# A change to a kernel

A Trainium2 kernel in raw Bass. Each change is traced through the code before it is run; then its result is given, and at the end why.

## The inputs

From the reference program:

~~~python
D_MODEL = 1024
BATCH = 1
SEQ = 128
DEPTH = 1
DEC_BATCH = 1
DEC_SEQ = 128
PAST_LEN = 128
GRID_W = 64
D_S5 = 768
S5_H = 16
N_S5_GROUPS = D_S5 // S5_H
S5_STATE = 64
D_FNET = D_MODEL - D_S5
N_FNET_GROUPS = 4
FNET_GW = D_FNET // N_FNET_GROUPS
N_EXPERTS = 32
TOP_K = 4
D_FF = D_MODEL
SWIGLU_LIMIT = 7.0
SWIGLU_ALPHA = 1.702
RMS_EPS = 1e-6
DT_MIN = 1e-3
DT_MAX = 1e-1
POS_TEMP = 10000.0
kernel_name = 'hymba_s5_fnet_moe_diffusion_step'
_drawn_inputs = setup_inputs
def setup_inputs(seed: int = 0) -> dict:
    key = jax.random.key(seed)
    ks = jax.random.split(key, 32)
    f32 = jnp.float32
    def nrm(k, shape, scale):
        return scale * jax.random.normal(k, shape, f32)
    G, P, H, E, D = N_S5_GROUPS, S5_STATE, S5_H, N_EXPERTS, D_MODEL
    lam_im = jnp.broadcast_to(jnp.pi * jnp.arange(P, dtype=f32), (DEPTH, 2, G, P)) + nrm(ks[7], (DEPTH, 2, G, P), 0.01)
    return {
        'x_prompt': nrm(ks[0], (BATCH, SEQ, D), 1.0),
        'x_sample': nrm(ks[1], (DEC_BATCH, DEC_SEQ, D), 1.0),
        'c': nrm(ks[2], (DEC_BATCH, D), 1.0),
        'state_s5_re': nrm(ks[3], (DEC_BATCH, DEPTH, 2, G, P), 0.3),
        'state_s5_im': nrm(ks[4], (DEC_BATCH, DEPTH, 2, G, P), 0.3),
        'c_ctx': nrm(ks[5], (D,), 1.0),
        'w_ada': nrm(ks[6], (DEPTH, D, 6 * D), D ** -0.5),
        'b_ada': nrm(ks[8], (DEPTH, 6 * D), 0.01),
        'norm1_g': 1.0 + nrm(ks[9], (DEPTH, D), 0.02),
        'w_in': nrm(ks[10], (DEPTH, D, D), D ** -0.5),
        's5_lam_re': -0.5 + nrm(ks[11], (DEPTH, 2, G, P), 0.01),
        's5_lam_im': lam_im,
        's5_log_dt': jax.random.uniform(ks[12], (DEPTH, 2, G), f32, math.log(DT_MIN), math.log(DT_MAX)),
        's5_b_re': nrm(ks[13], (DEPTH, 2, G, P, H), (2 * H) ** -0.5),
        's5_b_im': nrm(ks[14], (DEPTH, 2, G, P, H), (2 * H) ** -0.5),
        's5_c_re': nrm(ks[15], (DEPTH, 2, G, H, P), (2 * P) ** -0.5),
        's5_c_im': nrm(ks[16], (DEPTH, 2, G, H, P), (2 * P) ** -0.5),
        's5_d': nrm(ks[17], (DEPTH, D_S5), 1.0),
        's5_w_glu': nrm(ks[18], (DEPTH, D_S5, D_S5), D_S5 ** -0.5),
        'w_fnet': nrm(ks[19], (DEPTH, N_FNET_GROUPS, FNET_GW, FNET_GW), FNET_GW ** -0.5),
        'w_out': nrm(ks[20], (DEPTH, D, D), D ** -0.5),
        'norm2_g': 1.0 + nrm(ks[21], (DEPTH, D), 0.02),
        'w_router': nrm(ks[22], (DEPTH, D, E), D ** -0.5),
        'b_router': nrm(ks[23], (DEPTH, E), 0.01),
        'w_gate': nrm(ks[24], (DEPTH, E, D, D_FF), D ** -0.5),
        'b_gate': nrm(ks[25], (DEPTH, E, D_FF), 0.01),
        'w_up': nrm(ks[26], (DEPTH, E, D, D_FF), D ** -0.5),
        'b_up': nrm(ks[27], (DEPTH, E, D_FF), 0.01),
        'w_down': nrm(ks[28], (DEPTH, E, D_FF, D), D_FF ** -0.5),
        'b_down': nrm(ks[29], (DEPTH, E, D), 0.01),
        'norm_f_g': 1.0 + nrm(ks[30], (D,), 0.02),
    }
def setup_inputs(seed=0):
    import zlib
    import numpy as np
    out = dict(_drawn_inputs(seed))
    spreads = {}
    factors = {'s5_lam_re': 3.835,
     'b_router': 3.139,
     'b_gate': 8.0,
     'b_up': 8.0,
     'b_down': 8.0,
     'norm_f_g': 2.764}
    for name, (base, spread) in spreads.items():
        noise = np.random.default_rng([zlib.crc32(name.encode()), seed]).standard_normal(out[name].shape)
        drawn = base * np.exp(spread * noise) if base else spread * noise
        out[name] = __import__('jax').numpy.asarray(drawn.astype(out[name].dtype))
    for name, factor in factors.items():
        out[name] = (out[name] * factor).astype(out[name].dtype)
    return out
~~~

## The kernel

This version passes the check below. Parts that the changes do not touch are left out, as marked.

~~~python
import math
from contextlib import ExitStack
import numpy as np
import concourse.bass as bass
from concourse import mybir
F32 = mybir.dt.float32
BF16 = mybir.dt.bfloat16
I32 = mybir.dt.int32
ALU = mybir.AluOpType
ACT = mybir.ActivationFunctionType
AX = mybir.AxisListType
P = 128
D = 1024
L = 128
KD = D // P
CH = 4
NC = L // CH
G = 48
NP = G // 2
HS = 16
ST = 64
DS5 = G * HS
NCT = DS5 // P
TC = 2 * NC
NE = 32
SL_ = 32
NR = NE + 4 * 2 * L // SL_
NRT = NR + 1
HALF = 512
QU = D // 4
MODW = 256
EPS = 1e-6
TWO_PI = 2.0 * math.pi
# ... lines 34 to 36 left out
ROUND_MAGIC = 1.5 * 2.0 ** 23
NSLOT = 12
SCRATCH = 1024
_C = {}
# ... lines 41 to 45 left out
CW = _w
def constant_tile(w_fnet):
    t = np.zeros((P, CW), np.float32)
    def put(name, a):
        t[:a.shape[0], _C[name][0]:_C[name][0] + a.shape[1]] = a
    put("ident", np.eye(P))
    put("ones", np.ones((P, P)))
    ssel = np.zeros((P, P))
    tok_stream = (np.arange(P) // NC) % 2
    for q in range(4):
        for s in range(2):
            ssel[32 * q + s] = tok_stream == s
    put("ssel", ssel)
    put("triu", np.triu(np.ones((P, P)), 1))
    r = np.arange(P)
    tt = CH * (r % NC) + r // NC
    ang = 2 * np.pi * np.outer(tt, tt) / L
    norm = 1.0 / np.sqrt(L * 64.0)
    put("cosL", np.cos(ang) * norm)
    put("sinL", np.sin(ang) * norm)
    ca = 2 * np.pi * np.outer(np.arange(64), np.arange(64)) / 64
    put("ccbd", np.kron(np.eye(2), np.cos(ca)))
    put("nscbd", -np.kron(np.eye(2), np.sin(ca)))
    put("iota", np.tile(np.arange(256.0), (P, 1)))
    put("eye", np.tile(np.eye(NE), (4, 1)))
    wf = np.zeros((P, 2, P), np.float32)
    for g in range(4):
        o = 64 * (g % 2)
        wf[o:o + 64, g // 2, o:o + 64] = w_fnet[0, g]
    put("wfbd", wf.reshape(P, 2 * P))
    return t
def position_table():
    t = np.arange(L)
    q = D // 4
    omega = (np.float32(1.0) / np.float32(10000.0) ** (np.arange(q, dtype=np.float32) / np.float32(q))).astype(np.float32)
    def emb(p):
        a = p.astype(np.float32)[:, None] * omega[None]
        return np.concatenate([np.sin(a), np.cos(a)], -1)
    lat = np.concatenate([emb(t // 64), emb(t % 64)], -1).astype(np.float32)
    return token_rows(np.zeros((L, D), np.float32), lat)
def token_rows(ctx, lat):
    a = np.stack([ctx, lat]).reshape(2, NC, 2, 2, D)
    return a.transpose(3, 0, 1, 2, 4).reshape(P, 2 * D)
def channel_rows(w):
    return w.reshape(3, 8, 2, HS, -1).transpose(0, 2, 1, 3, 4).reshape(DS5, -1)
def by_partition(w, tiles):
    return w.reshape(tiles, P, -1).transpose(1, 0, 2).reshape(P, -1)
def laid_out(x):
    dp = lambda a: a[0, 0].transpose(0, 2, 1).reshape(P, G) if a.ndim == 5 else a[0].transpose(0, 2, 1).reshape(P, G)
    log_dt = np.repeat(x['s5_log_dt'][0][:, None, :], ST, axis=1).reshape(P, G)
    cond = np.stack([x['c_ctx'], x['c'][0]]).reshape(2, KD, P).transpose(2, 0, 1).reshape(P, 2 * KD)
    params = np.concatenate([dp(x['s5_lam_re']), dp(x['s5_lam_im']), dp(x['state_s5_re']), dp(x['state_s5_im']),
                             log_dt, cond], axis=1)
    b = np.stack([x['s5_b_re'][0], x['s5_b_im'][0]])
    bt = b.transpose(1, 3, 0, 2, 4).reshape(P, 2 * G * HS)
    c = np.stack([x['s5_c_re'][0], x['s5_c_im'][0]])
    ct = c.transpose(1, 4, 0, 2, 3).reshape(P, 2 * G * HS)
    rows = np.concatenate([x['b_ada'][0].reshape(6, 4, MODW), x['norm1_g'][0].reshape(1, 4, MODW),
                           x['norm2_g'][0].reshape(1, 4, MODW)]).transpose(1, 0, 2).reshape(4, 8 * MODW)
    skip = np.zeros((2, HS, NP, HS), np.float32)
    for h in range(HS):
        skip[:, h, :, h] = x['s5_d'][0].reshape(NP, 2, HS)[:, :, h].T
    w_ada = x['w_ada'][0].reshape(2, 4, P, 6, D).transpose(3, 0, 2, 1, 4).reshape(6, 2, P, 4 * D)
    w_glu = channel_rows(channel_rows(x['s5_w_glu'][0]).T).T
    w_out = np.concatenate([channel_rows(x['w_out'][0][:DS5]), x['w_out'][0][DS5:]])
    biases = np.concatenate([x['b_gate'][0], x['b_up'][0], x['b_down'][0]], axis=1)
    down = x['w_down'].reshape(1, NE, 4, P, 2, D).transpose(0, 1, 3, 2, 4, 5).reshape(1, NE, D, D)
    return [("constants", constant_tile(x['w_fnet'])), ("positions", position_table()),
            ("tokens", token_rows(x['x_prompt'][0], x['x_sample'][0])), ("params", params), ("b", bt), ("c", ct),
            ("rows", rows), ("skip", skip.reshape(2, HS, NP * HS)), ("w_ada", w_ada), ("w_in5", by_partition(x['w_in'][0][:, :DS5], KD)),
            ("w_inf", by_partition(x['w_in'][0][:, DS5:], KD)),
            ("w_glu", by_partition(w_glu, NCT)), ("w_out", by_partition(w_out, KD)),
            ("biases", np.tile(biases, (3, 1))), ("w_router", by_partition(x['w_router'][0], KD)),
            ("b_router", x['b_router']), ("w_gate", x['w_gate']), ("w_up", x['w_up']), ("w_down", down),
            ("norm_f_g", x['norm_f_g'])]
def build(nc, cst_d, pos_d, x_d, params_d, b_d, c_d, rows_d, skip_d, w_ada, w_in5, w_inf, w_glu, w_out, biases, w_router,
          b_router, w_gate, w_up, w_down, norm_f_g, y_prompt, y_sample, new_re, new_im):
    ctx = ExitStack()
    with ctx:
        BASE = 128 + SCRATCH
        SLOT = 4 * D * 4
        RING = BASE
        A_OFF = RING + 3 * SLOT
        B_OFF = A_OFF + 25344
        C_OFF = B_OFF + 24576
        W_OFF = C_OFF + 24576
        D_OFF = W_OFF + 18432
        U_OFF = D_OFF + 30720
        X_OFF = RING + 11 * SLOT
        HT_OFF = X_OFF + 8192
        F_OFF = RING + NSLOT * SLOT
        def at(name, off, shape, dt=F32):
            n = int(np.prod(shape[1:])) * (2 if dt == BF16 else 4)
            assert off + n <= 229344, name
            return nc.alloc_sbuf_tensor_at(name, shape, dt, offset=off)
        ring = [at(f"ring{i}", RING + i * SLOT, [P, 4, D]) for i in range(NSLOT)]
        HOME = (((9, 10), (5, 6), (3, 4)), ((7, 8), (1, 2), (11, 0)))
        pairs = {a: at(f"pair{a}", RING + a * SLOT, [P, KD, D]) for a in (1, 3, 5, 7, 9)}
        spare = at("spare", D_OFF, [P, 4, D])
        gm = at("gm", A_OFF, [P, 2, G, CH, HS])
        SL = at("SL", A_OFF, [P, NC + 1, 2, 2 * G])
        prod = at("prod", B_OFF, [P, G, CH, HS])
        pos = at("pos", B_OFF + 12288, [P, 2, D])
        h_tok = at("h_tok", B_OFF + 12288, [P, 2, D])
        uc = at("uc", B_OFF + 12288, [64, G, CH, HS])
        KK = at("KK", B_OFF, [P, 5, NP, HS])
        ufT = at("ufT", B_OFF + 7680, [P, 2, 2, L])
        Zs = at("Zs", B_OFF + 9728, [P, 2, 2, 256])
        braw = at("braw", B_OFF, [96, 3, D])
        T = at("T", B_OFF + 13824, [P, CH, NP, HS])
        Zg = at("Zg", B_OFF + 13824, [P, 3, CH, 8 * HS])
        zT = at("zT", A_OFF, [P, NCT, 256])
        GT = at("GT", C_OFF, [P, 2, NP, P])
        SC = at("SC", C_OFF, [P, 2, 2, NP, 2 * NC])
        w5 = at("w5", RING, [P, KD, DS5])
        wfn = at("wfn", RING + KD * DS5 * 4, [P, KD, D - DS5])
        rb = at("rb", RING, [P, 3, D])
        h_mid = at("h_mid", RING + 12288, [P, D])
        bb = at("bb", W_OFF, [P, 2, G, 3, HS])
        wglu = at("wglu", W_OFF, [P, NCT, DS5])
        ca = at("ca", D_OFF, [P, 2, 5, G, HS])
        wout = at("wout", RING + SLOT, [P, KD, D])
        U = at("U", U_OFF, [P, NP, TC])
        scan_p = at("scan_p", U_OFF + 6144, [P, 2, 2 * G])
        x_tok = at("x_tok", X_OFF, [P, 2, D])
        sc = at("sc", HT_OFF, [P, 16, G])
        Ap = at("Ap", HT_OFF + 3072, [P, 2, 5, G])
        P4 = at("P4", HT_OFF + 4992, [P, 2, CH, G])
        hT = at("hT", HT_OFF, [P, KD, 256])
        ycT = at("ycT", HT_OFF, [P, KD, 256])
        PT = at("PT", F_OFF, [P, 256])
        Fj = at("Fj", F_OFF + 1024, [P, 2, CH, G])
        Aj = at("Aj", F_OFF + 2560, [P, 2, CH, G])
        a4c = at("a4c", F_OFF + 4096, [P, 2, 2, 2 * G])
        scan_w = at("scan_w", F_OFF + 5632, [P, 2, 2, 2 * G])
        modT1 = at("modT1", F_OFF, [P, 2, KD, 2])
        h2 = at("h2", F_OFF, [P, 2, D])
        Bt = at("Bt", F_OFF + 8192, [P, 2, G, HS])
        bias3 = at("bias3", F_OFF + 8192, [96, 3, D], BF16)
        CO = F_OFF + 8192 + 6144
        cst = at("cst", CO, [P, CW])
        CB = CO + _C["triu"][0] * 4
        otmp = at("otmp", CO + _C["ccbd"][0] * 4, [P, HALF])
        selT = at("selT", CB, [P, 2 * P])
        Xs = at("Xs", CB + 1024, [P, QU])
        XT = at("XT", CB + 2048, [P, 2, P])
# ... lines 192 to 194 left out
        MD = CO + CW * 4
# ... lines 196 to 207 left out
        GA = MD + 6 * MODW * 4
# ... lines 209 to 228 left out
        END = RING + HOME[0][0][0] * SLOT
        x_end = at("x_end", END, [P, 2, D])
        g2s = at("g2s", END + 8192, [P, D])
        gfs = at("gfs", END + 12288, [P, D])
        yo = at("yo", RING + SLOT, [P, 2, D])
        sq_end = at("sq_end", RING + SLOT + 8192, [P, D])
        def C(name, rows=slice(None)):
            a, b = _C[name]
            return cst[rows, a:b]
        ps = ctx.enter_context(nc.psum_tensor("ps", [P, 8, HALF], F32))
        x_dram = nc.dram_tensor("x_between", [P, 2 * D], F32, kind="Internal").ap()
        mods_dram = nc.dram_tensor("mod_rows_kept", [2, 4, D], F32, kind="Internal").ap()
        S = {}
        def sem(name):
            if name not in S:
                S[name] = ctx.enter_context(nc.semaphore(name))
            return S[name]
        N_T = 10
        NB = 5
        STAGES = (("m12", 1), ("hT", 4), ("gt0", (6, 0)), ("m1T", (7,)), ("u0", (0, 1)), ("gt0b", (2, 3, 4, 5)), ("gt1", 6),
# ... lines 249 to 252 left out
        for n_, k_ in STAGES:
            first[n_] = len(bank_of)
            for i_ in range(k_ if isinstance(k_, int) else len(k_)):
                b_ = len(bank_of) % NB if isinstance(k_, int) else k_[i_]
                bank_of.append(b_)
                turn_of.append(uses[b_])
                uses[b_] += 1
        bank_full = sem("bank_full")
        bank_drained = [sem(f"bank_drained{b}") for b in range(8)]
        def bank(stage, i=0):
            return ps[:, bank_of[first[stage] + i], :]
        def claim(pe, stage, i=0):
            n = first[stage] + i
            if turn_of[n]:
                pe.wait_ge(bank_drained[bank_of[n]], turn_of[n])
            return bank(stage, i)
        def filled(eng, stage, i=0):
            eng.wait_ge(bank_full, first[stage] + i + 1)
            return bank(stage, i)
        def drained(ins, stage, i=0):
            ins.then_inc(bank_drained[bank_of[first[stage] + i]], 1)
        def emptied(eng, stage, i=0):
            n = first[stage] + i
            eng.wait_ge(bank_drained[bank_of[n]], turn_of[n] + 1)
        OUT = [[ps[:, dq, tau * QU:(tau + 1) * QU] for dq in range(4)] for tau in range(2)]
        pG, pU, pX, pY = (ps[:, b, 0:QU] for b in (4, 5, 6, 7))
        pA, pS, pT = (ps[:, b, QU:2 * QU] for b in (4, 5, 6))
        SPARE = 3
        EARLY = (((1, 0), 0), ((1, 1), 1), ((0, 0), 2), ((0, 1), SPARE), ((2, 0), 2), ((2, 1), 0), ((3, 0), 2), ((3, 1), 0),
                 ((4, 0), 2), ((4, 1), 1), ((5, 0), 0), ((5, 1), 2))
        early_home, early_turn, seen = {}, {}, [0] * 4
        for u_, h_ in EARLY:
            early_home[u_], early_turn[u_] = h_, seen[h_]
            seen[h_] += 1
        early_in = [sem(f"early_in{i}") for i in range(4)]
        early_used = [sem(f"early_used{i}") for i in range(4)]
        def early_tile(unit):
            h = early_home[unit]
            return spare if h == SPARE else ring[h]
        def early_wait(eng, unit):
            eng.wait_ge(early_in[early_home[unit]], 16 * (early_turn[unit] + 1))
            return early_tile(unit)
        def mod_bank(j):
            b, col = ((5, 0), (7, 0), (6, 0), (6, 1), (7, 0), (5, 0))[j]
            return ps[:, b, col * MODW:(col + 1) * MODW]
        block = ctx.enter_context(nc.Block())
        def tok_rows(j, s):
            b = (j % 2) * 64 + s * 32
            return slice(b, b + 32), j // 2
        def store_tokens(eng, j):
            for s, t in ((0, y_prompt), (1, y_sample)):
                rows, tau = tok_rows(j, s)
                eng.dma_start(t[0].rearrange("(c j) d -> j c d", j=CH)[j], yo[rows, tau, :]).then_inc(sem("y_out"), 16)
        W3 = (w_gate, w_up, w_down)
        UNITS = ("gate", "up", "down", "down_end")
        unit_in = [[sem(f"{turn}_expert_{u}_in") for u in UNITS] for turn in ("even", "odd")]
        unit_used = [sem(f"expert_{u}_used") for u in UNITS]
        def apart(turn, m):
            a, b = HOME[turn][m]
            return b != a + 1
        def tile_of(turn, m, k):
            a, b = HOME[turn][m]
            return (ring[a] if k < 4 else ring[b])[:, k % 4] if apart(turn, m) else pairs[a][:, k]
        def whole(w):
            return w.rearrange("(p k) c -> p (k c)", k=KD)
        def half(w, b):
            return w.rearrange("(p b k) c -> b p (k c)", p=P, b=2)[b]
        def lags(eng, g2, jj, i, n, x, m, signal):
            if n:
                r0 = 64 * g2
                eng.dma_start(T[r0 + 16 * jj:r0 + 16 * jj + 16, i:i + n, :, :].rearrange("p i k h -> p (i k h)"),
                              KK[r0 + 16 * x:r0 + 16 * x + 16, m:m + n, :, :].rearrange("p m k h -> p (m k h)"))\
                    .then_inc(sem(signal), 16)
        @block.sync
        def _(sp):
            def load(dst, src, s):
                sp.dma_start(dst, src).then_inc(sem(s), 16)
            def early(unit):
                h, turn = early_home[unit], early_turn[unit]
                if turn:
                    sp.wait_ge(early_used[h], turn)
                sp.dma_start(early_tile(unit)[:, :, :].rearrange("p k c -> p (k c)"), w_ada[unit[0], unit[1]])\
                    .then_inc(early_in[h], 16)
            load(PT[:, :], params_d, "params_in")
            load(cst[:, :], cst_d, "cst_in")
            early((1, 0))
            load(x_tok[:, :, :].rearrange("p t d -> p (t d)"), x_d, "x_in")
            early((1, 1))
            load(pos[:, :, :].rearrange("p t d -> p (t d)"), pos_d, "pos_in")
            load(Bt[:, :, :, :].rearrange("p r g h -> p (r g h)"), b_d, "b_in")
            sp.wait_ge(sem("cleared"), 4)
            for s in range(2):
                load(mod[s:P:32, :], rows_d[:, 0:6 * MODW], "rows_in")
                load(gains[s:P:32, :, :].rearrange("q n i -> q (n i)"), rows_d[:, 6 * MODW:8 * MODW], "rows_in")
            early((0, 0))
            early((0, 1))
            for h in range(2):
                sp.wait_ge(early_used[h], 1)
                load(w5[:, 4 * h:4 * h + 4, :].rearrange("p k c -> p (k c)"), w_in5[:, 4 * h * DS5:4 * (h + 1) * DS5], f"w5_in{h}")
            load(wfn[:, :, :].rearrange("p k c -> p (k c)"), w_inf, "wfn_in")
            for g2 in range(2):
                r0 = 64 * g2 + 32
                load(skip[r0:r0 + 16, :, :].rearrange("p k h -> p (k h)"), skip_d[g2], "skip_in")
            load(wrt[:, :, :].rearrange("p k e -> p (k e)"), w_router, "route_in")
            sp.wait_ge(early_used[SPARE], 1)
            for r in range(2):
                load(ca[:, r, 0, :, :].rearrange("p g h -> p (g h)"), c_d[:, r * G * HS:(r + 1) * G * HS], "c_in")
            early((2, 0))
            sp.wait_ge(bank_full, first["u1"] + 2)
            for unit in ((2, 1), (3, 0), (3, 1), (4, 0)):
                early(unit)
            sp.wait_ge(bank_full, first["uf"] + 1)
            for unit in ((4, 1), (5, 0), (5, 1)):
                early(unit)
            sp.wait_ge(sem("KK_ready"), 4)
            for jj in range(CH):
                lags(sp, 1, jj, 0, jj, 1, 5 - jj, "T_in")
                lags(sp, 1, jj, jj + 1, CH - 1 - jj, 0, 1, "T_in")
            sp.wait_ge(sem("skip_added"), 2)
            for jj in range(CH):
                lags(sp, 1, jj, jj, 1, 2, 0, "T_in")
            load(wglu[:, :, :].rearrange("p k c -> p (k c)"), w_glu, "wglu_in")
            sp.wait_ge(bank_full, first["yf"] + 1)
            load(brt[:, :], b_router, "route_in")
            sp.wait_ge(sem("T_in"), 16 * N_T)
            sp.wait_ge(sem("T_half_in"), 16 * N_T)
            load(braw[:, :, :].rearrange("p n d -> p (n d)"), biases, "braw_in")
            for i in (1, 2):
                sp.wait_ge(early_used[i], seen[i])
            load(wout[:, :, :].rearrange("p k c -> p (k c)"), w_out, "wout_in")
            def prefetch(e, m):
                load_matrix(W3[m][0, e], e, m)
            def load_matrix(w, turn, m):
                a, b = HOME[turn][m]
                sp.dma_start(pairs[a][:, :, :].rearrange("p k c -> p (k c)"), whole(w)).then_inc(unit_in[turn][m], 16)
            def load_half(w, turn, b):
                sp.dma_start(ring[HOME[turn][2][b]][:, :, :].rearrange("p k c -> p (k c)"), half(w, b))\
                    .then_inc(unit_in[turn][2 + b], 16)
            sp.wait_ge(sem("mod_sums"), 4)
            sp.wait_ge(sem("gs2_ready"), 1)
            for s in range(2):
                load(mods_dram[s].rearrange("j (q i) -> q j i", q=4),
                     mod[s:P:32, 2 * MODW:6 * MODW].rearrange("q (j i) -> q j i", j=4), "mods_out")
            sp.wait_ge(early_used[0], seen[0])
            sp.wait_ge(sem("mods_out"), 16 * 2)
            for b in range(4):
                load(rb[32 * b:32 * b + 32, :, :].rearrange("p n d -> p (n d)"),
                     mods_dram[b % 2:b % 2 + 1, 0:3, :].rearrange("s j d -> s (j d)").broadcast_to([32, 3 * D]), "rb_in")
            sp.wait_ge(bank_full, first["y"] + 3)
            prefetch(0, 0)
            sp.wait_ge(sem("bias_ready"), 1)
            sp.wait_ge(bank_full, first["zT"] + 3)
            prefetch(0, 1)
            sp.wait_ge(sem("yc_ready"), 3)
            prefetch(0, 2)
            prefetch(1, 0)
            sp.wait_ge(sem("x2_ready"), 2)
            load(x_dram[:, 0:D], x_tok[:, 0, :], "kept")
            sp.wait_ge(bank_full, first["o3"] + 1)
            prefetch(1, 1)
            sp.wait_ge(sem("x2_ready"), 4)
            load(x_dram[:, D:2 * D], x_tok[:, 1, :], "kept")
            sp.wait_ge(sem("kept"), 16 * 2)
            sp.wait_ge(bank_full, first["lg1"] + 1)
            sp.wait_ge(sem("h2_ready"), 4)
            load_half(w_down[0, 1], 1, 0)
            load_half(w_down[0, 1], 1, 1)
            def rounds_before(e):
                return sp.value_load(tbl[0:1, bass.ds(e + 2 * NRT, 1)], min_val=1, max_val=NR)
            sp.wait_ge(sem("tables"), 1)
            with sp.Fori(1, NE // 2) as pair:
                for turn in range(2):
                    e = 2 * pair + turn
                    done = rounds_before(e - 1)
                    for m in range(2):
                        sp.wait_ge(unit_used[m], done)
                        load_matrix(W3[m][0, bass.ds(e, 1)].rearrange("e f c -> (e f) c"), turn, m)
                    down = w_down[0, bass.ds(e, 1)].rearrange("e f c -> (e f) c")
                    if turn == 0:
                        sp.wait_ge(unit_used[3], done)
                        load_matrix(down, turn, 2)
                    else:
                        for b in range(2):
                            sp.wait_ge(unit_used[2 + b], done)
                            load_half(down, turn, b)
            done = rounds_before(NE - 1)
            sp.wait_ge(unit_used[0], done)
            for b in range(4):
                load(g2s[32 * b:32 * b + 32, :], mods_dram[b % 2:b % 2 + 1, 3, :].broadcast_to([32, D]), "gate2_back")
            load(x_end[:, :, :].rearrange("p t d -> p (t d)"), x_dram, "x_back")
            load(gfs[:, :], norm_f_g.rearrange("(a d) -> a d", a=1).broadcast_to([P, D]), "gainf_back")
            sp.wait_ge(sem("y_ready"), 1)
            for j in (0, 1):
                store_tokens(sp, j)
            sp.wait_ge(sem("y_out"), 16 * 8)
        def loc_out(copy, b, i, d):
            kb, r, g2 = i // 4, i // 2 % 2, i % 2
            at0, rows = g2 * G + 16 * kb, slice(64 * d, 64 * d + 64)
            chunks = b[rows].rearrange("p (c x) -> p c x", x=16)
            return copy(SL[rows, 1:NC + 1, r, at0:at0 + 16], chunks[:, ::-1, :] if d else chunks)
        def uc_out(copy, b, tau, n, jj):
            return copy(uc[:, 24 * n:24 * n + 24, 2 * tau + jj, :],
                        b[64 * jj:64 * jj + 64, 0:384].rearrange("p (g h) -> p g h", h=HS))
        def zt_out(copy, b, kb):
            return copy(zT[:, 2 * kb:2 * kb + 2, :].rearrange("p g (j x) -> p j g x", j=CH),
                        b.rearrange("p (j g x) -> p j g x", j=CH, g=2))
        def one_stream(a, s):
            return a.rearrange("p (a s c) -> p a s c", s=2, c=NC)[:, :, s, :]
        def state_rows(copy, t, d):
            rows = slice(64 * d, 64 * d + 64)
            chunks = slice(NC - 1 - t, NC - 5 - t if t < NC - 4 else None, -1) if d else slice(t, t + 4)
            return copy(SC[rows, :, :, :, :].rearrange("p r g k (s c) -> p (r g k s) c", c=NC)[:, :, chunks],
                        SL[rows, t:t + 4, :, :].rearrange("p t r x -> p (r x) t"))
        @block.gpsimd
        def _(pool):
            pool.memset(mod[:, :], 0.0).then_inc(sem("cleared"), 1)
            pool.memset(gains[:, :, :], 0.0).then_inc(sem("cleared"), 1)
            pool.memset(cs[:, :], 0.0).then_inc(sem("cleared"), 1)
            pool.memset(bb[:, :, :, :, :], 0.0).then_inc(sem("cleared"), 1)
            pool.wait_ge(sem("skip_in"), 32)
            pool.wait_ge(sem("KK_ready"), 4)
            for g2 in range(2):
                r0 = 64 * g2 + 32
                pool.tensor_tensor(KK[r0:r0 + 16, 0, :, :], KK[r0:r0 + 16, 0, :, :], skip[r0:r0 + 16, :, :], ALU.add)\
                    .then_inc(sem("skip_added"), 1)
            for jj in range(CH):
                lags(pool, 0, jj, 0, jj, 1, 5 - jj, "T_half_in")
# ... lines 480 to 504 left out
        def _(pe):
            ident = C("ident")
            def tr(out, src):
                k = src.shape[0]
                return pe.transpose(out, src, ident[0:k, 0:k])
            def full(ins):
                ins.then_inc(bank_full, 1)
# ... lines 512 to 531 left out
            def gt_bank(r, stage, i, at):
                b = claim(pe, stage, i)
                for n in range(4):
                    k = 4 * at + n
                    ins = tr(b[:, n * P:(n + 1) * P], gm[:, r, 2 * k:2 * k + 2, :, :].rearrange("p g j h -> p (g j h)"))
                full(ins)
            def turn_rows(b, j):
                for k in range(2):
                    c0 = j * MODW + k * P
                    ins = tr(b[:, k * P:(k + 1) * P], mod[:, c0:c0 + P])
                return ins
# ... lines 543 to 569 left out
            def project(n):
                for tau in range(2):
                    b = claim(pe, f"u{n}", tau)
                    for k in range(KD):
                        if n == 0 and tau == 0:
                            if k % 4 == 0:
                                pe.wait_ge(sem(f"w5_in{k // 4}"), 16)
                            pe.wait_ge((sem("hT_act"), sem("hT_dve"))[k // 2 % 2], 2 * (k % 2 + 1) + 4 * (k // 4))
                        ins = pe.matmul(b[:, 0:384], hT[:, k, tau * P:(tau + 1) * P], w5[:, k, n * 384:(n + 1) * 384],
                                        start=(k == 0), stop=(k == KD - 1))
                    full(ins)
# ... lines 581 to 711 left out
            def project_out(b, tau, dh, ks, first_k, last_k):
                for k in ks:
                    ins = pe.matmul(b, ycT[:, k, tau * P:(tau + 1) * P], wout[:, k, dh * HALF:(dh + 1) * HALF],
                                    start=(k == first_k), stop=(k == last_k), skip_group_check=True)
                return ins
            def turn_x2(b, tau, i):
                for n in range(4):
                    kt = 4 * i + n
                    ins = tr(b[:, n * P:(n + 1) * P], x_tok[:, tau, kt * P:(kt + 1) * P])
                full(ins)
            def logits(b, tau, i):
                for k in range(4 * i, 4 * i + 4):
                    ins = pe.matmul(b[:, 0:2 * NE], hT[:, k, tau * P:(tau + 1) * P], wrs[:, k, :, :],
                                    start=(k == 0), stop=(k == KD - 1))
                return ins
# ... lines 727 to 757 left out
            def gather(r):
                pe.wait_ge(sem("sel_ready"), r + 1)
                for tau in range(2):
                    for dq in range(4):
                        ins = pe.matmul(pX[32 * dq:32 * dq + 32, :], sel[:, tau, :],
                                        h2[:, tau, dq * QU:(dq + 1) * QU], start=(tau == 0), stop=(tau == 1),
                                        skip_group_check=True)
                ins.then_inc(sem("gathered"), 1)
            def turn_x(r):
                pe.wait_ge(sem("Xs_ready"), r + 1)
                for n in range(2):
                    ins = tr(pT[:, n * P:(n + 1) * P], Xs[:, n::2])
                ins.then_inc(sem("X_turned"), 1)
            pe.wait_ge(sem("mask_ready"), 1)
            b = claim(pe, "rk")
            for tau in range(2):
                ins = pe.matmul(b[0:NE, 64:65], gt[:, tau, :], C("ones")[:, 0:1], start=(tau == 0), stop=(tau == 1))
            pe.matmul(b[:, 0:NE], C("triu"), gt[:, 0, :], start=True, stop=True)
            pe.matmul(b[:, NE:2 * NE], C("ones"), gt[:, 0, :], start=True, stop=False)
            ins = pe.matmul(b[:, NE:2 * NE], C("triu"), gt[:, 1, :], start=False, stop=True)
            full(ins)
            pe.wait_ge(sem("rounds_ready"), 1)
            b = claim(pe, "cu")
            full(pe.matmul(b[0:NE, 0:1], C("triu", slice(0, NE))[:, 0:NE], cnt[:, 1:2], start=True, stop=True))
            pe.wait_ge(sem("h2_ready"), 4)
            gather(0)
            pe.wait_ge(sem("cmp_ready"), 1)
            b = claim(pe, "tb")
            pe.matmul(b[0:1, 0:NRT], C("ones", slice(0, NE))[:, 0:1], cmp[:, 0:NRT], start=True, stop=True)
            pe.matmul(b[0:1, NRT:2 * NRT], cnt[:, 1:2], cmp[:, 0:NRT], start=True, stop=True)
            pe.matmul(b[0:1, 2 * NRT + NE:2 * NRT + NE + 1], cnt[:, 1:2], C("ones", slice(0, NE))[:, 0:1], start=True, stop=True)
            full(pe.matmul(b[0:1, 2 * NRT:2 * NRT + NE], cnt[:, 1:2], C("triu", slice(0, NE))[:, 0:NE],
                           start=True, stop=True))
            turn_x(0)
            pe.wait_ge(sem("tables"), 1)
            total = pe.value_load(tbl[0:1, 2 * NRT + NE:2 * NRT + NE + 1], min_val=NE, max_val=NR)
            def scatter(r):
                pe.wait_ge(sem("ys_ready"), r + 2)
                pe.wait_ge(sem("selT_ready"), r + 2)
                for tau in range(2):
                    for dq in range(4):
                        rows = slice(32 * dq, 32 * dq + 32)
                        ins = pe.matmul(OUT[tau][dq], selT[rows, tau * P:(tau + 1) * P], ys[rows, :],
                                        start=False, stop=False, skip_group_check=True)
                ins.then_inc(sem("scattered"), 1)
            def expert_round(R, pair, turn):
                pe.wait_ge(sem("XT_ready"), R + 1)
                pe.wait_ge(sem("selb_ready"), R + 1)
                for m, out in ((0, pG), (1, pU)):
                    if m == 1:
                        pe.wait_ge(sem("selT_ready"), R + 1)
                    for fq in range(4):
                        pe.matmul(out[32 * fq:32 * fq + 32, :], selb[:, :], bias3[:, m, fq * QU:(fq + 1) * QU],
                                  start=True, stop=False, skip_group_check=True)
                    for k in range(KD):
                        if k == 0:
                            pe.wait_ge(unit_in[turn][m], 16 * pair + 16)
                        for fq in range(4):
                            ins = pe.matmul(out[32 * fq:32 * fq + 32, :], XT[:, k % 2, (k // 2) * 32:(k // 2) * 32 + 32],
                                            tile_of(turn, m, k)[:, fq * QU:(fq + 1) * QU], start=False,
                                            stop=(k == KD - 1), skip_group_check=True)
                    ins.then_inc(unit_used[m], 1)
                    if m == 0:
                        gather(R + 1)
                scatter(R - 1)
                for dq in range(4):
                    ins = pe.matmul(pY[32 * dq:32 * dq + 32, :], selb[:, :], bias3[:, 2, dq * QU:(dq + 1) * QU],
                                    start=True, stop=False, skip_group_check=True)
                ins.then_inc(sem("selb_free"), 1)
                pe.wait_ge(sem("act_ready"), R + 1)
                for n in range(2):
                    ins = tr(pA[:, n * P:(n + 1) * P], acts[:, n::2])
                ins.then_inc(sem("act_turned"), 1)
                turn_x(R + 1)
                pe.wait_ge(sem("selw_ready"), R + 1)
                for tau in range(2):
                    ins = tr(pS[:, tau * P:(tau + 1) * P], selw[:, tau, :, :].rearrange("p a b -> p (a b)"))
                ins.then_inc(sem("sel_turned"), 1)
                pe.wait_ge(sem("actT_ready"), R + 1)
                for k in range(KD):
                    if k == 0 or k == 4 and apart(turn, 2):
                        pe.wait_ge(unit_in[turn][2 + k // 4], 16 * pair + 16)
                    for dq in range(4):
                        ins = pe.matmul(pY[32 * dq:32 * dq + 32, :], actT[:, k % 2, (k // 2) * 32:(k // 2) * 32 + 32],
                                        tile_of(turn, 2, k)[:, dq * QU:(dq + 1) * QU], start=False, stop=(k == KD - 1),
                                        skip_group_check=True)
                    if k % 4 == 3:
                        ins.then_inc(unit_used[2 + k // 4], 1)
            for bb_ in range(8):
                if uses[bb_]:
                    pe.wait_ge(bank_drained[bb_], uses[bb_])
            pe.wait_ge(sem("out_cleared"), 4)
            def round_start(e):
                return pe.value_load(tbl[0:1, bass.ds(e + 2 * NRT, 1)], min_val=0, max_val=NR)
            with pe.Fori(0, NE // 2) as pair:
                for turn in range(2):
                    e = 2 * pair + turn
                    with pe.Fori(round_start(e), round_start(e + 1)) as R:
                        expert_round(R, pair, turn)
            scatter(total - 1)
        @block.scalar
        def _(act):
            def copy_signal(dst, src, stage, i, s):
                drained(act.copy(dst, src), stage, i)
                emptied(act, stage, i)
                act.sem_inc(sem(s), 1)
# ... lines 864 to 876 left out
            def per_stream(a):
                return a.rearrange("p (k g) -> p g k", g=2).unsqueeze(3).broadcast_to([P, 2, NP, 2])
            def a4(x, r):
                return a4c[:, x, r, :].rearrange("p (g k s) -> p g k s", g=2, s=2)
# ... lines 881 to 893 left out
            def gt_out(r, stage, i, at):
                b = filled(act, stage, i)
                drained(act.copy(GT[:, r, 4 * at:4 * at + 4, :], b.rearrange("p (k x) -> p k x", x=P)), stage, i)
                emptied(act, stage, i)
                act.sem_inc(sem("GT_ready"), 1)
# ... lines 899 to 910 left out
            def uc_halves(n):
                for tau in range(2):
                    b = filled(act, f"u{n}", tau)
                    uc_out(act.copy, b, tau, n, 0).then_inc(sem("uc_ready"), 1)
                    drained(uc_out(act.copy, b, tau, n, 1), f"u{n}", tau)
                    emptied(act, f"u{n}", tau)
                    act.sem_inc(sem("uc_ready"), 1)
# ... lines 918 to 939 left out
            def mod_sum(j):
                act.wait_ge(sem("mod_filled"), max(j, 3) + 1)
                act.activation(mod[:, j * MODW:(j + 1) * MODW], mod_bank(j), ACT.Identity, bias=1.0 if j == 4 else 0.0)\
                    .then_inc(sem("mod_sums"), 1)
            act.wait_ge(sem("ca_ready"), 1)
# ... lines 945 to 951 left out
            def lay_states(t, halves=(0, 1)):
                act.wait_ge(sem("state"), t + 3)
                for d in halves:
                    state_rows(act.copy, t, d).then_inc(sem("states_laid"), 1)
# ... lines 956 to 1009 left out
            act.wait_ge(sem("fso_ready"), 1)
            for r, t in ((0, new_re), (1, new_im)):
                for g2 in range(2):
                    act.dma_start(t.rearrange("a b d (k g) p -> (a b g) k d p", g=2)[g2],
                                  fso[NP * g2:NP * g2 + NP, r, :].rearrange("k (d p) -> k d p", d=2))\
                        .then_inc(sem("state_out"), 16)
            def norm2(tau):
                act.wait_ge(sem("x2_ready"), 2 * tau + 2)
                act.activation(h2[:, tau, :], x_tok[:, tau, :], ACT.Square, scale=D ** -0.5, accum_out=ss[:, tau:tau + 1])\
                    .then_inc(sem("ss_ready"), 1)
                act.wait_ge(sem("ss_ready"), 3 + tau)
                act.activation(ss[:, 4 + tau:5 + tau], ss[:, tau:tau + 1], ACT.Sqrt, bias=EPS).then_inc(sem("rms_ready"), 1)
            def scale_row(tau):
                act.wait_ge(sem("hg_ready"), tau + 1)
                act.wait_ge(sem("rs_ready"), tau + 2)
                act.mul(h_mid[:, :], h_mid[:, :], ss[:, 6 + tau:7 + tau]).then_inc(sem("hr_ready"), 1)
# ... lines 1026 to 1039 left out
            def empty_x(r):
                act.wait_ge(sem("gathered"), r + 1)
                act.copy(Xs[:, :], pX).then_inc(sem("Xs_ready"), 1)
# ... lines 1043 to 1045 left out
            with act.Fori(0, total) as R:
# ... lines 1047 to 1050 left out
                act.copy(selT[:, :], pS).then_inc(sem("selT_ready"), 1)
                act.wait_ge(unit_used[3], R + 1)
                act.copy(ys[:, :], pY).then_inc(sem("ys_ready"), 1)
            act.activation(ss[:, 2:3], ss[:, 6:7], ACT.Sqrt)
# ... lines 1055 to 1066 left out
        def _(dve):
            n_ = [0]
            def link(ins):
                n_[0] += 1
                ins.then_inc(sem("dve_chain"), 1)
                dve.wait_ge(sem("dve_chain"), n_[0])
            def tt(o, a, b_, op):
                link(dve.tensor_tensor(o, a, b_, op))
# ... lines 1075 to 1105 left out
            A = lambda r, m: Ap[:, r, m, :]
            tt(A(0, 1), v(4), v(9), ALU.mult)
            tt(A(1, 1), v(4), v(8), ALU.mult)
            def cmul(ore, oim, ar, ai, br, bi, t):
                tt(ore, ar, br, ALU.mult)
                tt(t, ai, bi, ALU.mult)
                tt(ore, ore, t, ALU.subtract)
                tt(oim, ar, bi, ALU.mult)
                tt(t, ai, br, ALU.mult)
                tt(oim, oim, t, ALU.add)
# ... lines 1116 to 1138 left out
            def mod_rows(j, gain=None):
                dve.wait_ge(sem("mod_filled"), (2, 1)[j])
                m = mod[:, j * MODW:(j + 1) * MODW]
                tt(m, mod_bank(j), m, ALU.add)
                if gain is not None:
                    link(dve.scalar_tensor_tensor(out=m, in0=m, scalar=1.0, in1=gains[:, gain, :], op0=ALU.add, op1=ALU.mult))
                dve.sem_inc(sem("mod_rows"), 1)
# ... lines 1146 to 1193 left out
            for i in range(12):
                link(loc_out(dve.tensor_copy, filled(dve, "loc", i), i, 1))
                dve.wait_ge(sem("loc_ready_act"), i + 1)
                dve.sem_inc(bank_drained[bank_of[first["loc"] + i]], 1)
            def both(step):
                return SL[:, step, :, :]
            for step in range(NC):
                link(dve.tensor_tensor(scan_w[:, :, :, :], a4c[:, :, :, :],
                                       both(step).unsqueeze(1).broadcast_to([P, 2, 2, 2 * G]), ALU.mult))
                link(dve.tensor_tensor(scan_p[:, :, :], scan_w[:, 0, :, :], scan_w[:, 1, ::-1, :], ALU.add))
                dve.tensor_tensor(both(step + 1), both(step + 1), scan_p[:, :, :], ALU.add).then_inc(sem("state"), 1)
                dve.wait_ge(sem("state"), step + 1)
            state_rows(dve.tensor_copy, NC - 4, 1).then_inc(sem("states_laid"), 1)
# ... lines 1207 to 1221 left out
            def residual(tau, dh, stage, i=0):
                h = slice(dh * HALF, (dh + 1) * HALF)
                b = filled(dve, stage, i)
                tt(otmp[:, :], b, rb[:, 0, h], ALU.mult)
                dve.sem_inc(bank_drained[bank_of[first[stage] + i]], 1)
                tt(x_tok[:, tau, h], x_tok[:, tau, h], otmp[:, :], ALU.add)
                dve.sem_inc(sem("x2_ready"), 1)
            def scales(tau):
                dve.wait_ge(sem("rms_ready"), 2 + tau)
                link(dve.reciprocal(ss[:, 6 + tau:7 + tau], ss[:, 4 + tau:5 + tau]))
                dve.sem_inc(sem("rs_ready"), 1)
                tt(rsm[:, tau, :], lgc[:, NE:NE + 2], ss[:, 6 + tau:7 + tau].broadcast_to([P, 2]), ALU.mult)
            def logits(tau):
                b = filled(dve, f"lg{tau}")
                link(dve.scalar_tensor_tensor(out=lg[:, tau, :], in0=b[:, 0:NE], scalar=rsm[:, tau, 0:1], in1=lgc[:, 0:NE],
                                              op0=ALU.mult, op1=ALU.add))
                link(dve.scalar_tensor_tensor(out=lg[:, tau, :], in0=b[:, NE:2 * NE], scalar=rsm[:, tau, 1:2],
                                              in1=lg[:, tau, :], op0=ALU.mult, op1=ALU.add))
                dve.sem_inc(bank_drained[bank_of[first[f"lg{tau}"]]], 1)
# ... lines 1241 to 1287 left out
            def bias_row(e):
                dve.tensor_copy(selb[:, :], cst[0:96, bass.ds(e + _C["eye"][0], 1)].broadcast_to([96, SL_]))\
                    .then_inc(sem("selb_ready"), 1)
            bias_row(0)
# ... lines 1292 to 1304 left out
            def expert_of(r):
                e = dve.value_load(tbl[0:1, bass.ds(r, 1)], min_val=0, max_val=NE - 1)
                base = dve.value_load(tbl[0:1, bass.ds(r + NRT, 1)], min_val=0, max_val=256 - SL_)
                return e, cst[:, bass.ds(base + lo, SL_)]
            def select(r):
                e, slots = expert_of(r)
                for tau in range(2):
                    ins = dve.tensor_scalar(sel[:, tau, :], slots, rank[:, tau, bass.ds(e, 1)], None, ALU.is_equal)
                ins.then_inc(sem("sel_ready"), 1)
                return e
            def select_weighted(r):
                e, slots = expert_of(r)
                for tau in range(2):
                    ins = dve.tensor_scalar(selw[:, tau, :, :], slots.unsqueeze(1).broadcast_to([P, 4, SL_]),
                                            rank[:, tau, bass.ds(e, 1)], comb[:, tau, bass.ds(e, 1)],
                                            ALU.is_equal, ALU.mult)
                ins.then_inc(sem("selw_ready"), 1)
            with dve.Fori(0, total) as R:
                dve.wait_ge(sem("gathered"), R + 1)
                e1 = select(R + 1)
                select_weighted(R)
                dve.wait_ge(unit_used[0], R + 1)
                dve.tensor_scalar(gcl[:, :], pG, 7.0, None, ALU.min).then_inc(sem("gcl_ready"), 1)
                dve.wait_ge(unit_used[1], R + 1)
                dve.tensor_scalar(upc[:, :], pU, 7.0, -7.0, ALU.min, ALU.max).then_inc(sem("upc_ready"), 1)
                dve.wait_ge(sem("upc_ready"), R + 1)
# ... lines 1331 to 1358 left out
_OUTS = [(1, L, D), (1, L, D), (1, 1, 2, G, ST), (1, 1, 2, G, ST)]
def kernel(**inputs):
# ... lines 1361 to 1364 left out
    for name, a in laid_out({k: np.asarray(v) for k, v in inputs.items()}):
        a = np.ascontiguousarray(a)
        arrays[f"in_{name}"] = a
        args.append(nc.dram_tensor(f"in_{name}", a.shape, mybir.dt.from_np(a.dtype), kind="ExternalInput").ap())
    for i, shape in enumerate(_OUTS):
        args.append(nc.dram_tensor(f"out_{i}", shape, F32, kind="ExternalOutput").ap())
# ... lines 1371 to 1374 left out
~~~

## The check

Each version is built for the chip and then run in the instruction-level simulator with its race detector on. The run must end, and the outputs must be finite and agree with the reference within bounds. A version can fail by a data race, a semaphore race, a deadlock, NaN or inf, wrong values, a read of memory that it has not written, or a refusal by the build. The simulator fills memory that was never written with NaN and refuses most reads of bytes that still belong to an earlier tile.

## Change 1, to the kernel above

~~~diff
--- before.py
+++ after.py
@@ -109,6 +109,7 @@
     w_glu = channel_rows(channel_rows(x['s5_w_glu'][0]).T).T
     w_out = np.concatenate([channel_rows(x['w_out'][0][:DS5]), x['w_out'][0][DS5:]])
     biases = np.concatenate([x['b_gate'][0], x['b_up'][0], x['b_down'][0]], axis=1)
+    both = np.concatenate([x['w_gate'].reshape(NE, P, KD * D), x['w_up'].reshape(NE, P, KD * D)], axis=2)
     down = x['w_down'].reshape(1, NE, 4, P, 2, D).transpose(0, 1, 3, 2, 4, 5).reshape(1, NE, D, D)
     return [("constants", constant_tile(x['w_fnet'])), ("positions", position_table()),
             ("tokens", token_rows(x['x_prompt'][0], x['x_sample'][0])), ("params", params), ("b", bt), ("c", ct),
@@ -116,10 +117,10 @@
             ("w_inf", by_partition(x['w_in'][0][:, DS5:], KD)),
             ("w_glu", by_partition(w_glu, NCT)), ("w_out", by_partition(w_out, KD)),
             ("biases", np.tile(biases, (3, 1))), ("w_router", by_partition(x['w_router'][0], KD)),
-            ("b_router", x['b_router']), ("w_gate", x['w_gate']), ("w_up", x['w_up']), ("w_down", down),
+            ("b_router", x['b_router']), ("w_both", both), ("w_down", down),
             ("norm_f_g", x['norm_f_g'])]
 def build(nc, cst_d, pos_d, x_d, params_d, b_d, c_d, rows_d, skip_d, w_ada, w_in5, w_inf, w_glu, w_out, biases, w_router,
-          b_router, w_gate, w_up, w_down, norm_f_g, y_prompt, y_sample, new_re, new_im):
+          b_router, w_both, w_down, norm_f_g, y_prompt, y_sample, new_re, new_im):
     ctx = ExitStack()
     with ctx:
         BASE = 128 + SCRATCH
@@ -139,8 +140,8 @@
             assert off + n <= 229344, name
             return nc.alloc_sbuf_tensor_at(name, shape, dt, offset=off)
         ring = [at(f"ring{i}", RING + i * SLOT, [P, 4, D]) for i in range(NSLOT)]
-        HOME = (((9, 10), (5, 6), (3, 4)), ((7, 8), (1, 2), (11, 0)))
-        pairs = {a: at(f"pair{a}", RING + a * SLOT, [P, KD, D]) for a in (1, 3, 5, 7, 9)}
+        HOME = (((7, 8), (9, 10), (5, 6)), ((1, 2), (3, 4), (11, 0)))
+        pairs = {a: at(f"pair{a}", RING + a * SLOT, [P, KD, D]) for a in (5,)}
         spare = at("spare", D_OFF, [P, 4, D])
         gm = at("gm", A_OFF, [P, 2, G, CH, HS])
         SL = at("SL", A_OFF, [P, NC + 1, 2, 2 * G])
@@ -303,7 +304,7 @@
             for s, t in ((0, y_prompt), (1, y_sample)):
                 rows, tau = tok_rows(j, s)
                 eng.dma_start(t[0].rearrange("(c j) d -> j c d", j=CH)[j], yo[rows, tau, :]).then_inc(sem("y_out"), 16)
-        W3 = (w_gate, w_up, w_down)
+        quads = {a: at(f"quad{a}", RING + a * SLOT, [P, 2 * KD, D]) for a in (1, 7)}
         UNITS = ("gate", "up", "down", "down_end")
         unit_in = [[sem(f"{turn}_expert_{u}_in") for u in UNITS] for turn in ("even", "odd")]
         unit_used = [sem(f"expert_{u}_used") for u in UNITS]
@@ -312,6 +313,8 @@
             return b != a + 1
         def tile_of(turn, m, k):
             a, b = HOME[turn][m]
+            if m < 2:
+                return quads[HOME[turn][0][0]][:, m * KD + k]
             return (ring[a] if k < 4 else ring[b])[:, k % 4] if apart(turn, m) else pairs[a][:, k]
         def whole(w):
             return w.rearrange("(p k) c -> p (k c)", k=KD)
@@ -381,10 +384,15 @@
                 sp.wait_ge(early_used[i], seen[i])
             load(wout[:, :, :].rearrange("p k c -> p (k c)"), w_out, "wout_in")
             def prefetch(e, m):
-                load_matrix(W3[m][0, e], e, m)
-            def load_matrix(w, turn, m):
+                src = w_both[e, :, m * KD * D:(m + 1) * KD * D] if m < 2 else whole(w_down[0, e])
+                load_matrix(src, e, m)
+            def load_matrix(src, turn, m):
                 a, b = HOME[turn][m]
-                sp.dma_start(pairs[a][:, :, :].rearrange("p k c -> p (k c)"), whole(w)).then_inc(unit_in[turn][m], 16)
+                dst = pairs[a] if m == 2 else quads[HOME[turn][0][0]][:, m * KD:(m + 1) * KD]
+                sp.dma_start(dst[:, :, :].rearrange("p k c -> p (k c)"), src).then_inc(unit_in[turn][m], 16)
+            def load_both(src, turn):
+                sp.dma_start(quads[HOME[turn][0][0]][:, :, :].rearrange("p k c -> p (k c)"), src)\
+                    .then_inc(unit_in[turn][0], 16)
             def load_half(w, turn, b):
                 sp.dma_start(ring[HOME[turn][2][b]][:, :, :].rearrange("p k c -> p (k c)"), half(w, b))\
                     .then_inc(unit_in[turn][2 + b], 16)
@@ -399,17 +407,17 @@
                 load(rb[32 * b:32 * b + 32, :, :].rearrange("p n d -> p (n d)"),
                      mods_dram[b % 2:b % 2 + 1, 0:3, :].rearrange("s j d -> s (j d)").broadcast_to([32, 3 * D]), "rb_in")
             sp.wait_ge(bank_full, first["y"] + 3)
-            prefetch(0, 0)
+            prefetch(0, 1)
             sp.wait_ge(sem("bias_ready"), 1)
             sp.wait_ge(bank_full, first["zT"] + 3)
-            prefetch(0, 1)
+            prefetch(0, 2)
             sp.wait_ge(sem("yc_ready"), 3)
-            prefetch(0, 2)
-            prefetch(1, 0)
+            prefetch(0, 0)
+            prefetch(1, 1)
             sp.wait_ge(sem("x2_ready"), 2)
             load(x_dram[:, 0:D], x_tok[:, 0, :], "kept")
             sp.wait_ge(bank_full, first["o3"] + 1)
-            prefetch(1, 1)
+            prefetch(1, 0)
             sp.wait_ge(sem("x2_ready"), 4)
             load(x_dram[:, D:2 * D], x_tok[:, 1, :], "kept")
             sp.wait_ge(sem("kept"), 16 * 2)
@@ -424,13 +432,12 @@
                 for turn in range(2):
                     e = 2 * pair + turn
                     done = rounds_before(e - 1)
-                    for m in range(2):
-                        sp.wait_ge(unit_used[m], done)
-                        load_matrix(W3[m][0, bass.ds(e, 1)].rearrange("e f c -> (e f) c"), turn, m)
+                    sp.wait_ge(unit_used[1], done)
+                    load_both(w_both[bass.ds(e, 1)].rearrange("e p x -> (e p) x"), turn)
                     down = w_down[0, bass.ds(e, 1)].rearrange("e f c -> (e f) c")
                     if turn == 0:
                         sp.wait_ge(unit_used[3], done)
-                        load_matrix(down, turn, 2)
+                        load_matrix(whole(down), turn, 2)
                     else:
                         for b in range(2):
                             sp.wait_ge(unit_used[2 + b], done)
@@ -811,7 +818,7 @@
                                   start=True, stop=False, skip_group_check=True)
                     for k in range(KD):
                         if k == 0:
-                            pe.wait_ge(unit_in[turn][m], 16 * pair + 16)
+                            pe.wait_ge(unit_in[turn][m], 16 * pair + 16 if m == 0 else 16)
                         for fq in range(4):
                             ins = pe.matmul(out[32 * fq:32 * fq + 32, :], XT[:, k % 2, (k // 2) * 32:(k // 2) * 32 + 32],
                                             tile_of(turn, m, k)[:, fq * QU:(fq + 1) * QU], start=False,
~~~

### Trace

1. Hunks in order.
- `laid_out`: adds `both`, shape [32, 128, 16384], gate columns then up columns; `w_both` replaces `w_gate`, `w_up` in the list and in `build`'s arguments, in matching order.
- `HOME`: even gate (7,8), up (9,10), down (5,6); odd gate (1,2), up (3,4), down (11,0). `pairs` keeps only slot 5.
- `W3` is removed; `quads` at slots 1 and 7, each [128, 16, 1024] fp32.
- `tile_of`: m<2 reads `quads[...][:, m*KD+k]`.
- `prefetch`, `load_matrix` and the new `load_both`, which signals `unit_in[turn][0]` only.
- Prefetch order is permuted.
- Sync loop: one wait on `unit_used[1]`, one DMA; the wait on `unit_used[0]` goes.
- PE: the wait on `unit_in[turn][1]` becomes a constant 16.
- Not in the diff but moved: `END = RING + HOME[0][0][0] * SLOT` goes from slot 9 to slot 7.

2. Layout. `whole(w)` gave partition p the rows 8p..8p+7; `reshape(NE, P, KD*D)` gives the same. In the quad, index m*8+k is matrix m, row 8p+k, which `tile_of` reads. Values match.

3. Space. SLOT is 16384, RING is 1152. `quad7` ends at 1152+11*16384 = 181376, which is X_OFF and below 229344. `quad1` spans slots 1–4, `pair5` slots 5–6, `quad7` slots 7–10, odd down 11 and 0. No two homes overlap. `pairs[a]` is now used only for turn 0, m=2 (a=5); for turn 1 `apart` is true and `ring` is used.

4. Does any prefetch land on bytes still in use? Slots by wait:
- after `first["y"]+3`: old (0,0) to 9,10; new (0,1) to 9,10.
- after `bias_ready` and `zT+3`: old (0,1) to 5,6; new (0,2) to 5,6.
- after `yc_ready` 3: old 3,4 and 7,8; new (0,0) to 7,8 and (1,1) to 3,4.
- after `o3+1`: old (1,1) to 1,2; new (1,0) to 1,2, over `wout`.
Each slot keeps the wait that freed it. The tensors are hand-placed, so the bytes decide, and they are identical.

5. PE waits on `unit_in`. Pair 0: each of the four gate and up semaphores gets 16 from its own prefetch; the waits are 16 and 16. Pair 1, turn 0: `load_both` raises `unit_in[0][0]` to 32; PE waits 16*1+16 = 32 at m=0, k=0. At m=1 it waits `unit_in[0][1] >= 16`, already true. The up half came in the same DMA, and the Trainium skill, "DMA: Bandwidth & Descriptors", states that the full 16 means all data has landed. The m=0 wait precedes the m=1 matmuls in PE's stream. Pair 15 waits 256 = 16 + 15*16. No count falls short, so no deadlock here.

6. Can two DMAs share `unit_in[turn][0]` in flight? The load of expert e waits `unit_used[1] >= done`, with `done = rounds_before(e-1)`, the number of rounds of experts 0..e-2. `total` has `min_val=NE` and `rounds_before` has `min_val=1`; the lines that compute the round counts are left out. Expert e-2's round waited for the previous DMA on that semaphore before incrementing `unit_used[1]`. One DMA at a time.

7. Is dropping the `unit_used[0]` wait safe? The quad overwrites gate and up of expert e-2. In each round the gate matmuls precede the up matmuls, and `unit_used[1]` rides on the last up matmul. The Trainium skill, "TensorE: Matmul & The Clock Gate", states that matmuls start and end in program order. So `unit_used[1] >= done` covers the gate reads as well.

8. The `load_both` DMA has 128 partitions of 65536 contiguous bytes on both sides, fp32 to fp32, from SP. 16384 elements divide evenly, so the descriptor count stays far below 65,535 per engine. Whether the builder accepts a 64 KiB row, the Trainium skill does not say; no printed rule forbids it.

9. Tail loads. END is now slot 7. `x_end` takes END..END+8192, `g2s` +8192..+12288, `gfs` +12288..+16384: exactly slot 7. Before, slot 9 was the first half of the even gate; slot 7 is now the first half of the even gate (`quad7[:, 0:4]`). The wait is `sp.wait_ge(unit_used[0], done)` with `done = rounds_before(31)`, all rounds of experts 0..30. Expert 30 is the last even expert, so its gate reads are complete. Its load finished too, since PE waited 256 on `unit_in[0][0]` first. Expert 30's up reads use slots 9,10, and expert 31 uses 1–4, 11, 0. Slot 7 is free.

10. `yo` and `sq_end` did not move: `yo` is RING+SLOT, 8192 bytes, `sq_end` the next 4096, both in slot 1. Slot 1 held the odd up matrix; it now holds the odd gate, k=0..2. The last reader changes from expert 31's up matmuls to its gate matmuls, which come earlier in the same round. The writers of `yo` and `sq_end` are left out. Any wait that ordered them after the last up matmul also orders them after the gate matmuls, by step 7. The last DMA into slot 1 (expert 31) was waited on at m=0 of its first round.

11. Even down in slots 5,6. The loop waits `unit_used[3] >= done` before `load_matrix(whole(down), turn, 2)`. `whole` moved to the caller, and `prefetch` applies it to `w_down[0, e]`. PE waits `unit_in[0][2] >= 16*pair+16` at k=0; `prefetch(0, 2)` supplies the first 16. `unit_used[3]` rides on k=7, after every read of `pair5`. Odd halves are unchanged in slots 11 and 0.

12. Could the reordered prefetch create a cycle? All waits before the prefetches (`y`, `zT`, `bias_ready`, `yc_ready`, `o3`, `x2_ready`) come from stages before the expert loop, and none of those stages waits on `unit_in`. In the loop, SP at e waits for rounds up to e-2, whose loads were issued earlier. For e=2: `unit_used[1]` and `unit_used[3]` need only expert 0's three prefetches. The chain advances.

13. Weighing. No step reached a fault. The riskiest new access is `load_both` writing gate and up under a single wait, closed by `sp.wait_ge(unit_used[1], done)` with matmul order, and read under `pe.wait_ge(unit_in[turn][0], 16*pair+16)`. The silently moved END follows the even gate and is closed by `sp.wait_ge(unit_used[0], done)`. A residual risk is a build refusal of the 64 KiB row. The version should pass.

Verdict before the run: it passes the check (chance of passing: 82 in 100).

### Result

The version passed the check.

## Why change 1 passed

A near version read memory that it had not written, or went out of bounds:

~~~text
RuntimeError: Attempt to read data for sbuf tensor pair7_64 (id: 21) accessed memory that's potentially conflicting with
  - quad7_154 (line 141, 
~~~

From that version to this one:

~~~diff
--- before.py
+++ after.py
@@ -142,5 +142,5 @@
         ring = [at(f"ring{i}", RING + i * SLOT, [P, 4, D]) for i in range(NSLOT)]
         HOME = (((7, 8), (9, 10), (5, 6)), ((1, 2), (3, 4), (11, 0)))
-        pairs = {a: at(f"pair{a}", RING + a * SLOT, [P, KD, D]) for a in (1, 3, 5, 7, 9)}
+        pairs = {a: at(f"pair{a}", RING + a * SLOT, [P, KD, D]) for a in (5,)}
         spare = at("spare", D_OFF, [P, 4, D])
         gm = at("gm", A_OFF, [P, 2, G, CH, HS])
@@ -314,4 +314,6 @@
         def tile_of(turn, m, k):
             a, b = HOME[turn][m]
+            if m < 2:
+                return quads[HOME[turn][0][0]][:, m * KD + k]
             return (ring[a] if k < 4 else ring[b])[:, k % 4] if apart(turn, m) else pairs[a][:, k]
         def whole(w):
@@ -387,5 +389,6 @@
             def load_matrix(src, turn, m):
                 a, b = HOME[turn][m]
-                sp.dma_start(pairs[a][:, :, :].rearrange("p k c -> p (k c)"), src).then_inc(unit_in[turn][m], 16)
+                dst = pairs[a] if m == 2 else quads[HOME[turn][0][0]][:, m * KD:(m + 1) * KD]
+                sp.dma_start(dst[:, :, :].rearrange("p k c -> p (k c)"), src).then_inc(unit_in[turn][m], 16)
             def load_both(src, turn):
                 sp.dma_start(quads[HOME[turn][0][0]][:, :, :].rearrange("p k c -> p (k c)"), src)\
~~~

The change holds because gate and up are now written and read under one tensor name. `prefetch` goes through `dst = pairs[a] if m == 2 else quads[...]`, `load_both` writes `quads[...]`, and `tile_of` returns `quads[HOME[turn][0][0]][:, m * KD + k]` for `m < 2`.

The rule comes from the simulator's check and from the message: most reads under one name are refused when the bytes belong to another tensor. The near version lacked the `m < 2` branch, so PE read the even gate through `pairs[7]`. Its prefetches wrote `pairs[a]`, but `load_both` wrote `quad7`. The refused read of `pair7_64` against `quad7_154` is likely expert 2's first gate matmul, after the first `load_both`. Both names start at slot 7 with the same layout, so the values were likely right on a chip (not run).

Beside the wait for 16 kept at m=1, which covers the prefetched up matrix, the ordering rests on two waits. `sp.wait_ge(unit_used[1], done)` covers the gate reads as well, since the Trainium skill, "TensorE: Matmul & The Clock Gate", has matmuls start and end in program order. PE's wait on `unit_in[turn][0]` at m=0, for 32 at pair 1, covers both halves of the single DMA. The pass settles nothing about the chip.

The trace in hindsight. The forecast was right. Steps 5 and 7 decided the ordering; the slot table of step 4 recounts correctly.

Step 4 is false in "The tensors are hand-placed, so the bytes decide": the simulator also tracks names, as the near version's refusal of `pair7_64` against `quad7_154` shows. No step tested that risk; steps 2 and 3 only touched it, by noting that `tile_of` reads the quad and that `pairs[a]` is left to the even down matrix.

Step 6 rested on left-out round counts, step 10 on the left-out writers of `yo` and `sq_end`, step 12 on left-out stages. The result settles step 8's doubt: the build accepted 65536-byte rows. Steps 6 and 10 raised no race in the simulator. Step 10's "k=0..2" fits the bytes of `yo` and `sq_end`; the whole of slot 1 holds k=0..3 of the odd gate, which does not change its argument.

To carry over. When a change lays a new hand-placed tensor over bytes that older tensors cover, check that every instruction that reads those bytes uses the same name as the DMA that last filled them, in the prefetch and in the loop. When two loads merge into one DMA, check that the remaining wait covers the readers of both halves.
